# A change to a kernel

A Trainium2 kernel in raw Bass. Each change is traced through the code before it is run; then its result is given, and at the end why.

## The inputs

From the reference program:

~~~python
D_MODEL = 1024
BATCH = 1
SEQ = 256
DEPTH = 2
CHUNK = 64
RET_HEADS = 4
RET_DK = 128
RET_DV = 256
CA_HEADS = 8
CA_DH = 64
CA_LEFT_CHUNKS = 8
REL_CLIP = 256
DA_HEADS = 4
DA_DH = 64
Q_BLOCK = 128
FFN_HIDDEN = -(-8 * D_MODEL // (3 * 256)) * 256
ROPE_THETA = 10000.0
LN_EPS = 1e-5
NEG_INF = -1e30
DEEPNORM_ALPHA = (2.0 * DEPTH) ** 0.25
DEEPNORM_BETA = (8.0 * DEPTH) ** -0.25
N_BRANCHES = 3
RET_QK_W = RET_HEADS * RET_DK
RET_V_W = RET_HEADS * RET_DV
CA_W = CA_HEADS * CA_DH
DA_QK_W = 2 * DA_HEADS * DA_DH
DA_V_W = DA_HEADS * 2 * DA_DH
IN_WIDTHS = (RET_QK_W, RET_QK_W, RET_V_W, RET_V_W, CA_W, CA_W, CA_W, DA_QK_W, DA_QK_W, DA_V_W, N_BRANCHES * D_MODEL)
IN_IS_VALUE = (False, False, True, False, False, False, True, False, False, True, False)
IN_TOTAL = sum(IN_WIDTHS)
PLE_DIM = 256
D_FF = 2752
M_HEADS = 4
M_HEAD_DIM = 256
M_WIDTH = M_HEADS * M_HEAD_DIM
M_CHUNK = 64
CONV_K = 4
A_Q_HEADS = 16
A_KV_HEADS = 4
A_HEAD_DIM = 64
WINDOW = 128
EPS = 1e-6
def setup_inputs(seed=0):
    out = dict(first_inputs(seed))
    for name, value in second_inputs(seed + 1).items():
        if name != "x":
            out[name + "_2"] = value
    return out
def setup_inputs(seed=0):
    import zlib
    import numpy as np
    out = dict(_drawn_inputs(seed))
    spreads = {}
    factors = {'ret_norm_g': 8.0,
     'ca_rel_bias': 8.0,
     'da_lambda_q1': 8.0,
     'da_lambda_k1': 2.721,
     'da_lambda_q2': 7.694,
     'da_lambda_k2': 7.15,
     'da_norm_g': 8.0,
     'w_branch_b': 4.731,
     'b_merge': 8.0,
     'ffn1_norm_2': 3.943,
     'mix_norm_2': 3.29,
     'm_conv_b_2': 54.379,
     'm_igate_b_2': 200.0,
     'm_out_norm_2': 5.442,
     'a_q_norm_2': 8.0,
     'a_k_norm_2': 8.0,
     'a_sinks_2': 27.095,
     'ffn2_norm_2': 4.027,
     'ple_norm_2': 36.626}
    for name, (base, spread) in spreads.items():
        noise = np.random.default_rng([zlib.crc32(name.encode()), seed]).standard_normal(out[name].shape)
        drawn = base * np.exp(spread * noise) if base else spread * noise
        out[name] = __import__('jax').numpy.asarray(drawn.astype(out[name].dtype))
    for name, factor in factors.items():
        out[name] = (out[name] * factor).astype(out[name].dtype)
    return out
~~~

## The kernel

This version passes the check below. Parts that the changes do not touch are left out, as marked.

~~~python
import math
from contextlib import ExitStack
import concourse.bass as bass
import numpy as np
from concourse import mybir
F32 = mybir.dt.float32
F32R = mybir.dt.float32r
I32 = mybir.dt.int32
ALU = mybir.AluOpType
ACT = mybir.ActivationFunctionType
AXX = mybir.AxisListType.X
P = 128
S = 256
R = S // P
D = 1024
KT = D // P
# ... lines 17 to 25 stand in the diff
DH, DDH = 4, 64
# ... lines 27 to 32 left out
MH, MDH = 4, 256
CONV_K = 4
AH, AKV, ADH = 16, 4, 64
# ... lines 36 to 47 stand in the diff
        self.dst = dst
        self.first = first
        self.form = form
        self.g = g
        self.gate = gate
        self.h = h
        self.half = half
        self.heads = heads
        self.i = i
        self.j = j
        self.kept = kept
        self.kg = kg
        self.kind = kind
        self.kt0 = kt0
        self.last = last
        self.last_chunks = last_chunks
        self.lhs = lhs
        self.m = m
        self.made = made
        self.n = n
        self.new = new
        self.nk = nk
        self.nth = nth
        self.o = o
# ... lines 72 to 78 stand in the diff
        self.s = s
        self.scale = scale
        self.slot = slot
        self.src = src
        self.t = t
# ... lines 84 to 89 stand in the diff
    def __init__(self):
        self.steps = []
        self.units = []
        self.t = self.s = self.o = self.rows = self.roped = self.probs = self.n_gate = 0
        self.d = [0, 0]
        self.cc = {}
# ... lines 96 to 101 stand in the diff
    def next_t(self):
        self.t += 1
        return self.t - 1
    def next_s(self):
        self.s += 1
        return self.s - 1
    def next_o(self):
        self.o += 1
        return self.o - 1
    def unit(self, w, lhs, kt0, nk, n, pair, nth, first, last, after_t, form="rows"):
        u = len(self.units)
        self.units.append((w, kt0, nk, n))
        self.add("unit", u=u, lhs=lhs, kt0=kt0, nk=nk, n=n, pair=pair, nth=nth, first=first, last=last,
                 after_t=after_t, form=form)
        return u
# ... lines 117 to 128 stand in the diff
    def split_rows(src, dst, nkt, scale=1.0, rows=0, after_o=0):
        for r in range(R):
            for kg in range(0, nkt, 4):
                last = p.next_t()
                p.add("split", t=last, src=src, dst=dst, tile=r, kg=kg, scale=scale, rows=rows, after_o=after_o)
        return last
# ... lines 135 to 137 left out
    t_x = split_rows("x", "x", KT)
    p.add("lambda")
    q = {}
    for i, (name, c0, buf, off) in enumerate([
# ... lines 142 to 144 left out
        if name in ("rq", "rk"):
            q[name + "_rope"] = p.add("rope", of=q[name], src=buf, heads=RH, half=RDK // 2, table="ret", n=p.count("roped"))
# ... lines 147 to 162 stand in the diff
        if i >= 1:
# ... lines 164 to 175 stand in the diff
            p.add("ca_s", h=i, s=p.next_s(), after_t=t_c)
# ... lines 177 to 186 left out
    t_b = split_rows("cq", "ob", 4, after_o=o + 1)
    for src in ("dq", "dk"):
# ... lines 189 to 191 left out
    for i in range(DH + 2):
# ... lines 193 to 196 left out
        if 1 <= i <= DH:
            tt[i - 1] = p.next_t()
            p.add("probs_T", h=i - 1, t=tt[i - 1], of="da", n=i, slot=(2 * (i - 1)) % 4)
        if i >= 2:
# ... lines 201 to 214 stand in the diff
        p.add("resid", c=c, n=j, old=ALPHA, new=1.0)
    p.add("norm", which=0, rows=p.count("rows"))
# ... lines 217 to 220 left out
def plan_ffn(p, w_gate, w_up, w_down, width, up_at, t_x, old=1.0, new=0.5):
    nch = -(-width // 256)
    turned = None
    for c in range(nch + 1):
        if c < nch:
# ... lines 226 to 232 left out
            made = ch
        if c >= 1:
            pw = min(256, width - 256 * (c - 1))
            turned = p.next_t()
            p.add("split_act", t=turned, i=c - 1, width=pw, made=before)
        before = made
# ... lines 239 to 246 stand in the diff
    for j in range(2):
        p.add("resid", c=Step(u=ends[j], pair=j, nth=nth[j]), n=j, old=old, new=new)
def plan_block2():
    p = Plan()
    def split_rows(src, dst, nkt, scale=1.0, rows=0, after_o=0):
        for r in range(R):
            for kg in range(0, nkt, 4):
                last = p.next_t()
                p.add("split", t=last, src=src, dst=dst, tile=r, kg=kg, scale=scale, rows=rows, after_o=after_o)
        return last
# ... lines 257 to 259 left out
    def ffn(name, which):
        plan_ffn(p, name + "_w_gate", name + "_w_up", name + "_w_down", F2, None, rms(which))
# ... lines 262 to 329 stand in the diff
        p.add("resid", c=c, n=j, old=1.0, new=1.0)
    ffn("ffn2", 2)
# ... lines 332 to 341 stand in the diff
        self.nc, self.base, self.end = nc, base, end
    def at(self, name, offset, shape, dt=F32):
# ... lines 344 to 346 left out
        return self.nc.alloc_sbuf_tensor_at(name, list(shape), dt, offset=self.base + offset), offset + size
def build(nc, plan1, plan2, a):
    plans = [plan1, plan2]
    with ExitStack() as ctx:
        def sem(name):
            return ctx.enter_context(nc.semaphore(name))
        psum = [ctx.enter_context(nc.psum_tensor(f"bank{i}", [P, 512], F32)) for i in range(8)]
        DB, TB, SB, OB = psum[0:4], psum[4:6], psum[6], psum[7]
        w_loaded = [sem(f"w_loaded{i}") for i in range(NRAW)]
# ... lines 356 to 360 left out
        d_done = [sem(f"d_done{i}") for i in range(4)]
# ... lines 362 to 364 left out
        s_ready = sem("s_ready")
# ... lines 366 to 368 left out
        rows = sem("rows")
        roped = sem("roped")
        tanh_done = sem("tanh_done")
        maxed = sem("maxed")
        soft = sem("soft")
        mixed = sem("mixed")
        gates = sem("gates")
        silu = sem("silu")
# ... lines 377 to 387 stand in the diff
        squared = sem("squared")
        summed = sem("summed")
# ... lines 390 to 396 stand in the diff
        p_bias = sem("p_bias")
# ... lines 398 to 419 left out
        def buf(name, shape, dt=F32, at=None):
            nonlocal o
            if at is None:
                b[name], o = mem.at(name, o, shape, dt)
            else:
                b[name], end = mem.at(name, at, shape, dt)
                return end
        q0 = o
# ... lines 428 to 431 left out
        c0 = o
# ... lines 433 to 435 left out
        for n in ("dq", "dk", "dv"):
            buf(n, [P, R, 512])
# ... lines 438 to 443 stand in the diff
        buf("oc_l", [P, 4, S], F32R, at=end)
        end = buf("act_h", [P, 22, S], F32R, at=q0)
# ... lines 446 to 461 left out
        end = buf("ffn_s", [P, 2, R, 256], at=g0)
        buf("ffn_a", [P, 2, R, 256], at=end)
# ... lines 464 to 477 stand in the diff
        buf("aqT", [P, 8, S])
# ... lines 479 to 481 left out
        end = buf("ib", [P, R, MH, P], at=m_o0)
        buf("lfb", [P, R, MH, P], at=end)
        buf("Pn2", [P, 4, 384])
# ... lines 485 to 490 stand in the diff
        buf("gain", [P, 2, D])
# ... lines 492 to 506 left out
        rc, c1, v, y, tn = scr[:, 64:80], scr[:, 80:84], scr[:, 84:124], scr[:, 124:164], scr[:, 164:204]
# ... lines 508 to 531 left out
        for block_no, plan in enumerate(plans):
# ... lines 533 to 538 left out
            with nc.Fori(0, DEPTH) as layer:
                with nc.Block() as block:
# ... lines 541 to 553 left out
                        def link(ins):
                            chain[0] += 1
                            ins.then_inc(pool_chain, 1)
                            pool.wait_ge(pool_chain, chain[0])
# ... lines 558 to 614 left out
                    def _(act):
                        chain = [0]
                        def link(ins):
                            chain[0] += 1
                            ins.then_inc(act_chain, 1)
                            act.wait_ge(act_chain, chain[0])
# ... lines 621 to 643 left out
                        for st in steps:
# ... lines 645 to 688 left out
                            elif k in ("ca_s", "da_s"):
                                n = st.h if k == "ca_s" else st.g
                                act.wait_ge(maxed, n + 1 + (CH if k == "da_s" else 0))
# ... lines 692 to 696 left out
                                last.then_inc(soft, 1)
                            elif k == "probs_T":
                                act.wait_ge(t_ready[st.t % 2], st.t // 2 + 1)
# ... lines 700 to 706 stand in the diff
                                act.activation(lamv[:, 2:4], lamv[:, 0:2], ACT.Exp).then_inc(lam_exp, 1)
# ... lines 708 to 714 stand in the diff
                                    for bank in range(4):
                                        act.wait_ge(d_done[bank], st.last_chunks[bank // 2] + 1)
# ... lines 717 to 719 left out
                                if st.which < 3:
                                    act.wait_ge(rows, st.rows)
# ... lines 722 to 728 left out
                            elif k == "m_log":
                                act.wait_ge(logs, 1)
                                act.activation(lnf, absf, ACT.Exp, scale=-1.0).then_inc(logs, 1)
# ... lines 732 to 738 stand in the diff
                                act.wait_ge(unit_done, st.c.u + 1)
                                for r in range(R):
                                    bank = DB[2 * st.c.pair + r]
                                    link(act.activation(b["aqk"][:, r, 1024:1280], bank[:, 0:256], ACT.Copy))
                                    act.activation(b["av"][:, r, :], bank[:, 256:512], ACT.Copy)\
# ... lines 744 to 757 stand in the diff
                                last.then_inc(soft, 1)
# ... lines 759 to 761 left out
                            elif k == "m_pv":
                                act.wait_ge(o_ready, st.o + 1)
                                act.wait_ge(rec_done, st.h + 1)
                                for r in range(R):
                                    scale = rec2[:, 4 * r + st.h:4 * r + st.h + 1]
                                    link(act.activation(b["junk2"][:, :], OB[:, r * MDH:(r + 1) * MDH], ACT.Square, scale=scale,
                                                        accum_out=ss2[:, 2 * st.h + r:2 * st.h + r + 1]))
                                for r in range(R):
                                    scale = rec2[:, 4 * r + st.h:4 * r + st.h + 1]
# ... lines 771 to 773 left out
                            elif k == "m_fin":
                                act.wait_ge(rows, st.rows)
                                act.dma_start(b["gain"][:, 0, :], row("gain_ffn2")).then_inc(p_gain[0], 16)
                            elif k == "a_turn":
                                act.wait_ge(t_ready[st.t % 2], st.t // 2 + 1)
                                dst = b["akT"][:, :, :] if st.half == 2 else b["aqT"][:, 4 * st.half:4 * st.half + 4, :]
                                act.activation(dst[:, :, st.tile * P:st.tile * P + P],
# ... lines 781 to 787 stand in the diff
                                    last = act.activation(part, part, ACT.Exp, bias=nmx2[:, at:at + 1],
# ... lines 789 to 791 left out
                                last.then_inc(soft, 1)
# ... lines 793 to 798 left out
                    def _(dve):
                        chain = [0]
                        def link(ins):
                            chain[0] += 1
                            ins.then_inc(dve_chain, 1)
                            dve.wait_ge(dve_chain, chain[0])
# ... lines 805 to 823 left out
                        for st in steps:
# ... lines 825 to 856 left out
                                    dve.scalar_tensor_tensor(dst, b["gt"][:, st.j, r, :], 1.0, DB[bank][:, :], ALU.add,
                                                             ALU.mult).then_inc(d_done[bank], 1)
# ... lines 859 to 915 left out
                            elif k == "da_fin":
# ... lines 917 to 924 left out
                                last.then_inc(rows, 1)
                            elif k == "gate":
                                dve.wait_ge(unit_done, st.c.u + 1)
                                dve.wait_ge(p_gate, 16)
# ... lines 929 to 942 stand in the diff
                                    if st.b:
                                        dve.wait_ge(d_done[bank], st.c.nth + 1)
                                        last = dve.tensor_tensor(m, m, g, ALU.add)
                                        if st.rows and r == R - 1:
                                            last.then_inc(rows, 1)
                            elif k == "resid":
                                dve.wait_ge(unit_done, st.c.u + 1)
                                for r in range(R):
# ... lines 951 to 956 left out
                                    ins.then_inc(d_done[bank], 1)
                            elif k == "norm":
                                for bank in range(4):
                                    dve.wait_ge(d_done[bank], st.last_chunks[bank // 2] + 1)
                                dve.wait_ge(p_norm, 16 * (st.which + 1))
# ... lines 962 to 967 left out
                                for r in range(R):
# ... lines 969 to 972 left out
# ... lines 973 to 982 stand in the diff
                                slot, count = {0: (0, 1), 1: (1, 1), 2: (0, 3), 3: (1, 2)}[st.which]
                                dve.wait_ge(p_gain[slot], 16 * count)
# ... lines 985 to 987 left out
                                last.then_inc(rows, 1)
# ... lines 989 to 992 left out
                            elif k == "m_log":
                                dve.wait_ge(unit_done, st.c.u + 1)
                                dve.wait_ge(p_vec, 16)
                                for r in range(R):
                                    bank = 2 * st.c.pair + r
                                    dve.tensor_tensor(ifv[:, 8 * r:8 * r + 8], DB[bank][:, 0:8], b["vec2"][:, 144:152], ALU.add)\
                                       .then_inc(d_done[bank], 1)
# ... lines 1000 to 1008 left out
                            elif k == "conv":
                                dve.wait_ge(unit_done, st.c.u + 1)
                                dve.wait_ge(p_conv, 16)
                                for ct in range(2):
# ... lines 1013 to 1016 left out
                                    for back in (1, 2, 3):
                                        ins = dve.scalar_tensor_tensor(t[:, back:S], DB[bank][:, 0:S - back],
                                                                       w[:, 3 - back:4 - back], t[:, back:S], ALU.mult, ALU.add)
# ... lines 1020 to 1029 stand in the diff
                                last = dve.scalar_tensor_tensor(t, b["gt"][:, st.i % 2, :, 0:256], 1.0, t, ALU.add, ALU.mult)
                                last.then_inc(conv_out, 1)
                            elif k == "a_norm":
                                for r in range(R):
                                    dve.wait_ge(squared, r + 1)
                                    dve.tensor_reduce(ssq[:, 20 * r:20 * r + 20], b["sq"][:, :].rearrange(
                                        "p (h k) -> p h k", h=AH + AKV), AXX, ALU.add).then_inc(summed, 1)
# ... lines 1037 to 1039 left out
                            elif k == "m_gate":
# ... lines 1041 to 1047 stand in the diff
                                dve.wait_ge(s_ready, st.s + 1)
                                dve.wait_ge(p_bias, 16)
# ... lines 1050 to 1055 left out
                                                         0.0, ALU.add, ALU.max, mx2[:, h:h + 1]).then_inc(s_done, 1)
# ... lines 1057 to 1067 stand in the diff
                                    ins = dve.tensor_tensor_reduce(b["Pn"][:, h, part], SB[:, part], b["Pn"][:, h, part],
# ... lines 1069 to 1077 left out
                            elif k == "m_fin":
# ... lines 1079 to 1086 left out
                                last.then_inc(rows, 1)
                            elif k == "aa_s":
                                dve.wait_ge(s_ready, st.s + 1)
                                n = st.h
                                sink = b["vec2"][:, 128 + n:129 + n]
                                dve.tensor_tensor_reduce(b["Pn"][:, n % 4, 0:256], SB[:, 0:256], b["masks"][:, 1, :],
                                                         ADH ** -0.5, sink, ALU.add, ALU.max, mx2[:, 16 + n:17 + n])
                                dve.tensor_tensor_reduce(b["Pn"][:, n % 4, 256:384], SB[:, 256:384], b["masks"][:, 1, 128:256],
# ... lines 1095 to 1103 left out
                                ins.then_inc(maxed, 1)
                            elif k == "aa_out":
# ... lines 1106 to 1112 stand in the diff
                                for r in range(R):
                                    dst = b["aqk"][:, r, ADH * g:ADH * g + 256].rearrange("p (h n) -> p h n", h=4)
# ... lines 1115 to 1117 left out
                            elif k in ("merge2", "ple"):
                                dve.wait_ge(unit_done, st.c.u + 1)
                                for r in range(R):
# ... lines 1121 to 1142 stand in the diff
                                    dve.wait_ge(silu, 2 * st.m + r + 1)
                                    if st.width < 256:
                                        dve.memset(b["ffn_a"][:, st.i % 2, r, st.width:256], 0.0)
                                    dve.tensor_tensor(b["ffn_a"][:, st.i % 2, r, 0:st.width], b["ffn_s"][:, st.i % 2, r, 0:st.width],
                                                      DB[bank][:, st.width:2 * st.width], ALU.mult).then_inc(d_done[bank], 1)
                    @block.tensor
                    def _(pe):
# ... lines 1150 to 1153 left out
                        for st in steps:
                            k = st.kind
                            if k == "unit":
                                if st.first and st.nth:
                                    for r in range(R):
                                        pe.wait_ge(d_done[2 * st.pair + r], st.nth)
# ... lines 1160 to 1164 left out
                                lh, ll = split_of[st.lhs]
                                s = st.u % NS
                                if st.form == "features":
                                    for ct in range(2):
                                        out = DB[2 * st.pair + ct][:, 0:S]
                                        for kt in range(st.nk):
                                            at = kt * st.n + ct * P
                                            w_h, w_l = wh[:, s, at:at + P], wl[:, s, at:at + P]
                                            pe.matmul(out, w_h, lh[:, kt, :], start=kt == 0, stop=False)
                                            pe.matmul(out, w_h, ll[:, kt, :], start=False, stop=False)
                                            last = pe.matmul(out, w_l, lh[:, kt, :], start=False, stop=kt == st.nk - 1)
                                    last.then_inc(unit_done, 1)
                                    continue
                                for r in range(R):
                                    out = DB[2 * st.pair + r][:, 0:st.n]
                                    for i in range(st.nk):
                                        kt = st.kt0 + i
                                        h, lo = lh[:, kt, r * P:r * P + P], ll[:, kt, r * P:r * P + P]
                                        w_h, w_l = wh[:, s, i * st.n:(i + 1) * st.n], wl[:, s, i * st.n:(i + 1) * st.n]
# ... lines 1184 to 1187 left out
                            elif k in ("split", "split_act", "turn", "a_turn", "probs_T"):
# ... lines 1189 to 1191 left out
                                if k == "split":
                                    if st.rows:
                                        pe.wait_ge(rows, st.rows)
# ... lines 1195 to 1206 left out
                                        src = [b["aqk"][:, st.tile, (4 * st.half + i) * P:(4 * st.half + i + 1) * P] for i in range(4)]
# ... lines 1208 to 1355 left out
    rope = np.zeros((S, 2, 96), f)
    for d, at in ((RDK, 0), (DDH, RDK // 2)):
# ... lines 1358 to 1373 left out
    at = 0
# ... lines 1375 to 1392 left out
    last_chunks = [0, 0]
    o = 0
    for st in p.steps:
        if st.kind in ("split", "split_act"):
# ... lines 1397 to 1411 left out
        if st.kind in ("norm", "rms"):
# ... lines 1413 to 1415 left out
        if st.kind in ("ret_fin", "da_fin", "m_fin"):
# ... lines 1417 to 1453 left out
~~~

## The check

Each version is built for the chip and then run in the instruction-level simulator with its race detector on. The run must end, and the outputs must be finite and agree with the reference within bounds. A version can fail by a data race, a semaphore race, a deadlock, NaN or inf, wrong values, a read of memory that it has not written, or a refusal by the build. The simulator fills memory that was never written with NaN and refuses most reads of bytes that still belong to an earlier tile.

## Change 1, to the kernel above

~~~diff
--- before.py
+++ after.py
@@ -17,9 +17,9 @@
 DEPTH = 2
 CHUNK = 64
 NEG = -1e30
-UNIT = 2048
-NRAW = 3
-NS = 2
+UNIT = 1024
+NRAW = 6
+NS = 4
 RH, RDK, RDV = 4, 128, 256
 CH, CDH = 8, 64
 GH = 8
@@ -36,12 +36,13 @@
 WINDOW = 128
 PLE = 256
 class Step:
-    def __init__(self, after_t=None, b=None, c=None, dst=None, first=None, form=None, g=None,
-                 gate=None, h=None, half=None, heads=None, i=None, j=None, kept=None, kg=None,
-                 kind=None, kt0=None, last=None, last_chunks=None, lhs=None, m=None, made=None,
-                 n=None, new=None, nk=None, nth=None, o=None, of=None, off=None, old=None,
-                 after_o=None, pair=None, roped=None, rows=None, s=None, scale=None, slot=None,
-                 src=None, t=None, table=None, tile=None, u=None, which=None, width=None):
+    def __init__(self, after_o=None, after_t=None, b=None, c=None, dst=None, first=None, form=None,
+                 g=None, gate=None, h=None, half=None, heads=None, i=None, j=None, kept=None,
+                 kg=None, kind=None, kt0=None, last=None, last_chunks=None, lhs=None, m=None,
+                 made=None, n=None, new=None, nk=None, nth=None, o=None, of=None, off=None,
+                 old=None, pair=None, roped=None, rows=None, s=None, scale=None, slot=None,
+                 src=None, t=None, table=None, tile=None, u=None, use=None, which=None, width=None):
+        self.after_o = after_o
         self.after_t = after_t
         self.b = b
         self.c = c
@@ -72,7 +73,6 @@
         self.of = of
         self.off = off
         self.old = old
-        self.after_o = after_o
         self.pair = pair
         self.roped = roped
         self.rows = rows
@@ -84,6 +84,7 @@
         self.table = table
         self.tile = tile
         self.u = u
+        self.use = use
         self.which = which
         self.width = width
 class Plan:
@@ -96,6 +97,19 @@
     def add(self, kind, **kw):
         self.steps.append(Step(kind=kind, **kw))
         return self.steps[-1]
+    def begin(self):
+        kept, self.steps = self.steps, []
+        return kept
+    def weave(self, before, dense, side):
+        n, done, put = sum(st.kind == "unit" for st in dense), 0, 0
+        self.steps = before
+        for st in dense:
+            self.steps.append(st)
+            if st.kind == "unit":
+                done += 1
+                upto = len(side) * done // n
+                self.steps += side[put:upto]
+                put = upto
     def count(self, name):
         self.cc[name] = self.cc.get(name, 0) + 1
         return self.cc[name]
@@ -117,12 +131,12 @@
     def next_d(self, pair):
         self.d[pair] += 1
         return self.d[pair] - 1
-    def chunk(self, w, lhs, nkt, n, pair, after_t, kmax=None):
+    def chunk(self, w, lhs, nkt, n, pair, after_t, form="rows"):
         nth = self.next_d(pair)
-        per = UNIT // 512
+        per = UNIT // n
         groups = [(k, min(per, nkt - k)) for k in range(0, nkt, per)]
         for i, (k0, nk) in enumerate(groups):
-            u = self.unit(w, lhs, k0, nk, n, pair, nth, i == 0, i == len(groups) - 1, after_t)
+            u = self.unit(w, lhs, k0, nk, n, pair, nth, i == 0, i == len(groups) - 1, after_t, form)
         return Step(u=u, pair=pair, nth=nth)
 def plan_block1():
     p = Plan()
@@ -147,16 +161,19 @@
     for j in range(2):
         c = p.chunk(("w_in", [(2048 + 512 * j, 2560 + 512 * j)]), "x", KT, 512, j, t_x)
         p.add("ret_gate", c=c, j=j)
+    before = p.begin()
+    for base, names in ((3072, ("cq", "ck", "cv")), (4608, ("dq", "dk", "dv"))):
+        for i, name in enumerate(names):
+            c = p.chunk(("w_in", [(base + 512 * i, base + 512 * i + 512)]), "x", KT, 512, len(q) % 2, t_x)
+            q[name] = p.add("keep", c=c, dst=name, off=0)
+            if name in ("dq", "dk"):
+                q[name + "_rope"] = p.add("rope", of=q[name], src=name, heads=GH, half=DDH // 2, table="da",
+                                          n=p.count("roped"))
+    dense = p.begin()
     for src in ("rq", "rk"):
         for r in range(R):
             t_r = p.next_t()
             p.add("turn", t=t_r, src=src, dst="qT" if src == "rq" else "kT", tile=r, roped=q[src + "_rope"].n, kept=None)
-    def keep3(names, base, rope):
-        for i, name in enumerate(names):
-            c = p.chunk(("w_in", [(base + 512 * i, base + 512 * i + 512)]), "x", KT, 512, i % 2, t_x)
-            q[name] = p.add("keep", c=c, dst=name, off=0)
-            if rope and i < 2:
-                q[name + "_rope"] = p.add("rope", of=q[name], src=name, heads=GH, half=DDH // 2, table="da", n=p.count("roped"))
     for i in range(RH + 1):
         if i < RH:
             q["ret_s", i] = p.add("ret_s", h=i, s=p.next_s(), after_t=t_r)
@@ -164,12 +181,27 @@
             p.add("ret_pv", h=i - 1, s=q["ret_s", i - 1].s, o=p.next_o(), kept=(q["rv0"], q["rv1"]))
     p.add("ret_fin", rows=p.count("rows"))
     t_a = split_rows("rg", "oa", KT, rows=p.cc["rows"])
-    keep3(("cq", "ck", "cv"), 3072, False)
+    p.weave(before, dense, p.begin())
+    def gate(b, j, pair):
+        c0 = 6144 + b * D + 512 * j
+        c = p.chunk(("w_in", [(c0, c0 + 512)]), "x", KT, 512, pair, t_x)
+        p.add("gate", c=c, b=b, j=j, n=p.count("gates"))
+    def merge(b, j, w, lhs, nkt, t_l, pair):
+        c = p.chunk((w, [(512 * j, 512 * j + 512)]), lhs, nkt, 512, pair, t_l)
+        p.add("merge", c=c, b=b, j=j, n=2 * b + j + 1, rows=p.count("rows") if b == 2 and j == 1 else None)
+    before = p.begin()
+    for j in range(2):
+        gate(0, j, j)
+    for j in range(2):
+        merge(0, j, "w_branch_a", "oa", KT, t_a, j)
+    for b in (1, 2):
+        for j in range(2):
+            gate(b, j, j)
+    dense = p.begin()
     for src in ("cq", "ck"):
         for r in range(R):
             t_c = p.next_t()
             p.add("turn", t=t_c, src=src, dst="qT" if src == "cq" else "kT", tile=r, roped=None, kept=q[src])
-    keep3(("dq", "dk", "dv"), 4608, True)
     tt = {}
     for i in range(CH + 2):
         if i < CH:
@@ -201,14 +233,10 @@
             p.add("da_pv", h=i - 2, o=p.next_o(), t=tt[i - 2], kept=q["dv"])
     p.add("da_fin", rows=p.count("rows"))
     t_c2 = split_rows("dq", "oc", 4, rows=p.cc["rows"])
-    for b, (w, lhs, nkt, t_l) in enumerate((("w_branch_a", "oa", KT, t_a), ("w_branch_b", "ob", 4, t_b),
-                                             ("w_branch_c", "oc", 4, t_c2))):
+    p.weave(before, dense, p.begin())
+    for b, w, lhs, t_l in ((1, "w_branch_b", "ob", t_b), (2, "w_branch_c", "oc", t_c2)):
         for j in range(2):
-            c0 = 6144 + b * D + 512 * j
-            cg = p.chunk(("w_in", [(c0, c0 + 512)]), "x", KT, 512, 0, t_x)
-            p.add("gate", c=cg, b=b, j=j, n=p.count("gates"))
-            cp = p.chunk((w, [(512 * j, 512 * j + 512)]), lhs, nkt, 512, 1, t_l)
-            p.add("merge", c=cp, b=b, j=j, n=p.cc["gates"], rows=p.count("rows") if b == 2 and j == 1 else None)
+            merge(b, j, w, lhs, 4, t_l, j)
     t_m = split_rows("merged", "x", KT, scale=0.5, rows=p.cc["rows"])
     for j in range(2):
         c = p.chunk(("w_out", [(512 * j, 512 * j + 512)]), "x", KT, 512, j, t_m)
@@ -239,8 +267,8 @@
     kt = -(-width // P)
     nth = [p.next_d(0), p.next_d(1)]
     ends = [0, 0]
-    for k0 in range(0, kt, 4):
-        nk = min(4, kt - k0)
+    for k0 in range(0, kt, UNIT // 512):
+        nk = min(UNIT // 512, kt - k0)
         for j in range(2):
             ends[j] = p.unit((w_down, [(512 * j, 512 * j + 512)]), "act", k0, nk, 512, j, nth[j], k0 == 0,
                              k0 + nk == kt, turned)
@@ -262,68 +290,83 @@
     p.add("p_split")
     ffn("ffn1", 0)
     t_x = rms(1)
-    c = p.next_d(0)
-    u = p.unit(("w_in", [(4096, 4104)]), "x", 0, KT, 8, 0, c, True, True, t_x)
-    p.add("m_log", c=Step(u=u, pair=0, nth=c))
+    def kept_rows(name, c0, dst, off, pair):
+        c = p.chunk(("w_in", [(c0, c0 + 512)]), "x", KT, 512, pair, t_x)
+        q[name] = p.add("keep_kv" if name == "akv" else "keep", c=c, dst=dst, off=off)
+    def convolved(i, pair):
+        c = p.chunk(("w_in", [(256 * i, 256 * i + 256)]), "x", KT, 256, pair, t_x, form="features")
+        p.add("conv", c=c, i=i)
+        q["conv", i] = c
     q = {}
-    for i in range(9):
-        if i < 8:
-            pair = (i + 1) % 2
-            nth = p.next_d(pair)
-            u = p.unit(("w_in", [(256 * i, 256 * i + 256)]), "x", 0, KT, 256, pair, nth, True, True, t_x, form="features")
-            q["conv", i] = p.add("conv", c=Step(u=u, pair=pair, nth=nth), i=i)
-        if i >= 1:
-            p.add("conv_silu", i=i - 1)
-    pair = 1
-    for i, (name, c0, dst, off) in enumerate([
-            ("aq0", 4104, "aqk", 0), ("aq1", 4616, "aqk", 512), ("akv", 5128, "aqk", 1024),
-            ("mv0", 2048, "mv", 0), ("mv1", 2560, "mv", 512)]):
-        c = p.chunk(("w_in", [(c0, c0 + 512)]), "x", KT, 512, (i + 1) % 2, t_x)
-        q[name] = p.add("keep_kv" if name == "akv" else "keep", c=c, dst=dst, off=off)
-        if name == "akv":
-            p.add("a_norm", kept=(q["aq0"], q["aq1"], q["akv"]))
+    c = p.chunk(("w_in", [(4096, 4104)]), "x", KT, 8, 0, t_x)
+    p.add("m_log", c=c)
+    for i, (name, c0, dst, off) in enumerate([("aq0", 4104, "aqk", 0), ("aq1", 4616, "aqk", 512),
+                                              ("akv", 5128, "aqk", 1024)]):
+        kept_rows(name, c0, dst, off, (i + 1) % 2)
+    p.add("a_norm", kept=(q["aq0"], q["aq1"], q["akv"]))
+    before = p.begin()
+    for i in range(4):
+        for k in range(2):
+            convolved(2 * i + k, k)
+            if i or k:
+                p.add("conv_silu", i=2 * i + k - 1, c=q["conv", 2 * i + k - 1])
+        if i < 2:
+            kept_rows(f"mv{i}", 2048 + 512 * i, "mv", 512 * i, 0)
+        else:
+            c = p.chunk(("w_in", [(3072 + 512 * (i - 2), 3584 + 512 * (i - 2))]), "x", KT, 512, 0, t_x)
+            p.add("m_gate", c=c, j=i - 2, which="gt_a")
+    p.add("conv_silu", i=7, c=q["conv", 7])
+    dense = p.begin()
+    for r in range(R):
+        for half in range(3):
+            t_a = p.next_t()
+            p.add("a_turn", t=t_a, tile=r, half=half)
+    tt = {}
+    def window_head(i):
+        if i < AH:
+            p.add("aa_s", h=i, s=p.next_s(), after_t=t_a)
+        if 1 <= i <= AH:
+            tt[i - 1] = p.next_t()
+            p.add("probs_T", h=i - 1, t=tt[i - 1], of="aa", n=i, slot=(i - 1) % 4)
+        if i >= 2:
+            h = i - 2
+            if h % 4 == 0:
+                q["o"] = p.next_o()
+            p.add("aa_pv", h=h, o=q["o"], t=tt[h], kept=q["akv"])
+            if h % 4 == 3:
+                p.add("aa_out", h=h, o=q["o"])
+    for i in range(AH + 2):
+        window_head(i)
+    t_a2 = split_rows("aqk", "ha", KT, after_o=q["o"] + 1)
+    p.weave(before, dense, p.begin())
+    before = p.begin()
+    gates2 = []
+    for of, which, c0 in (("hm", "gt", 5640), ("ha", "gt_a", 6664)):
+        for j in range(2):
+            cg = p.chunk(("w_in", [(c0 + 512 * j, c0 + 512 * j + 512)]), "x", KT, 512, j, t_x)
+            p.add("gate2", c=cg, of=of, which=which, j=j)
+            gates2.append(cg)
     for j in range(2):
-        c = p.chunk(("w_in", [(3072 + 512 * j, 3584 + 512 * j)]), "x", KT, 512, j, t_x)
-        p.add("m_gate", c=c, j=j)
-    tt = {}
+        cp = p.chunk(("w_branch_a", [(512 * j, 512 * j + 512)]), "ha", KT, 512, j, t_a2)
+        p.add("merge2", c=cp, gate=gates2[2 + j], which="gt_a", j=j, first=True)
+    dense = p.begin()
     for h in range(MH):
         p.add("m_arow", h=h, s=p.next_s())
     p.add("m_floor")
     for i in range(MH + 2):
         if i < MH:
             p.add("m_s", h=i, s=p.next_s())
-            s_of = p.s
         if 1 <= i <= MH:
             tt[i - 1] = p.next_t()
-            p.add("probs_T", h=i - 1, t=tt[i - 1], of="m", n=MH + i, slot=i - 1)
+            p.add("probs_T", h=i - 1, t=tt[i - 1], of="m", n=MH + AH + i, slot=i - 1)
         if i >= 2:
             p.add("m_pv", h=i - 2, o=p.next_o(), t=tt[i - 2], kept=(q["mv0"], q["mv1"]))
     p.add("m_fin", rows=p.count("rows"))
     t_m = split_rows("mo", "hm", KT, rows=p.cc["rows"])
-    for r in range(R):
-        for half in range(3):
-            t_a = p.next_t()
-            p.add("a_turn", t=t_a, tile=r, half=half)
-    for i in range(AH + 2):
-        if i < AH:
-            p.add("aa_s", h=i, s=p.next_s(), after_t=t_a)
-        if 1 <= i <= AH:
-            tt[i - 1] = p.next_t()
-            p.add("probs_T", h=i - 1, t=tt[i - 1], of="aa", n=MH + i, slot=(i - 1) % 4)
-        if i >= 2:
-            h = i - 2
-            if h % 4 == 0:
-                o = p.next_o()
-            p.add("aa_pv", h=h, o=o, t=tt[h], kept=q["akv"])
-            if h % 4 == 3:
-                p.add("aa_out", h=h, o=o)
-    t_a2 = split_rows("aqk", "ha", KT, after_o=o + 1)
-    for b, (w, lhs, t_l, c0) in enumerate((("w_branch_m", "hm", t_m, 5640), ("w_branch_a", "ha", t_a2, 6664))):
-        for j in range(2):
-            cg = p.chunk(("w_in", [(c0 + 512 * j, c0 + 512 * j + 512)]), "x", KT, 512, 0, t_x)
-            p.add("gate2", c=cg, j=j)
-            cp = p.chunk((w, [(512 * j, 512 * j + 512)]), lhs, KT, 512, 1, t_l)
-            p.add("merge2", c=cp, gate=cg, b=b, j=j, rows=p.count("rows") if b == 1 and j == 1 else None)
+    p.weave(before, dense, p.begin())
+    for j in range(2):
+        cp = p.chunk(("w_branch_m", [(512 * j, 512 * j + 512)]), "hm", KT, 512, j, t_m)
+        p.add("merge2", c=cp, gate=gates2[j], which="gt", j=j, first=False, rows=p.count("rows") if j == 1 else None)
     t_g = split_rows("merged", "x", KT, scale=0.5, rows=p.cc["rows"])
     for j in range(2):
         c = p.chunk(("w_out", [(512 * j, 512 * j + 512)]), "x", KT, 512, j, t_g)
@@ -332,10 +375,10 @@
     t_p = rms(3)
     for j in range(2):
         cg = p.chunk(("ple_gate_w", [(512 * j, 512 * j + 512)]), "x", KT, 512, 0, t_p)
-        p.add("gate2", c=cg, j=j)
+        p.add("gate2", c=cg, which="gt", j=j)
         nth = p.next_d(1)
         u = p.unit(("ple_proj_w", [(512 * j, 512 * j + 512)]), "p", 0, PLE // P, 512, 1, nth, True, True, None)
-        p.add("ple", c=Step(u=u, pair=1, nth=nth), gate=cg, j=j)
+        p.add("ple", c=Step(u=u, pair=1, nth=nth), gate=cg, which="gt", j=j)
     return p
 class Memory:
     def __init__(self, nc, base, end):
@@ -377,11 +420,9 @@
         lam_dot = sem("lam_dot")
         lam_exp = sem("lam_exp")
         bias_up = sem("bias_up")
-        normed = sem("normed")
         p_ready = sem("p_ready")
         logs = sem("logs")
         spread_out = sem("spread_out")
-        conv_done = sem("conv_done")
         conv_tanh = sem("conv_tanh")
         floored = sem("floored")
         rec_done = sem("rec_done")
@@ -390,7 +431,6 @@
         a_normed = sem("a_normed")
         sumsq = sem("sumsq")
         conv_out = sem("conv_out")
-        merged2_done = sem("merged2_done")
         p_emb = sem("p_emb")
         p_gain = [sem(f"p_gain{i}") for i in range(2)]
         p_conv = sem("p_conv")
@@ -438,6 +478,7 @@
         buf("ret_o", [P, R, D], at=q0)
         end = buf("oa_h", [P, KT, S], F32R, at=q0)
         buf("oa_l", [P, KT, S], F32R, at=end)
+        buf("gt_c", [P, 2, R, 512], at=q0)
         end = buf("ob_h", [P, 4, S], F32R, at=c0 + 4096)
         buf("ob_l", [P, 4, S], F32R, at=end)
         end = buf("oc_h", [P, 4, S], F32R, at=e0 + 4096)
@@ -464,14 +505,13 @@
         buf("junk", [P, 256])
         o1, o = o, q0
         buf("mT", [P, 16, S])
-        mv0 = o
         buf("mv", [P, R, D])
         buf("mo", [P, R, D])
         buf("aqk", [P, R, 1280])
         buf("av", [P, R, 256])
         end = buf("hm_h", [P, KT, S], F32R, at=q0)
         buf("hm_l", [P, KT, S], F32R, at=end)
-        end = buf("ha_h", [P, KT, S], F32R, at=mv0)
+        end = buf("ha_h", [P, KT, S], F32R, at=o)
         buf("ha_l", [P, KT, S], F32R, at=end)
         buf("akd", [P, R, AKV, 2, ADH])
         buf("sq", [P, 1280], at=o)
@@ -485,6 +525,7 @@
         buf("PT2", [P, 2, 384])
         g0 = o
         buf("gt2", [P, 2, R, 512])
+        buf("gt_a", [P, 2, R, 512])
         end = buf("ffn_s2", [P, 2, R, 256], at=g0)
         buf("ffn_a2", [P, 2, R, 256], at=end)
         buf("merged2", [P, R, D])
@@ -700,7 +741,7 @@
                                 act.activation(b["PT"][:, st.h % 2, :], TB[st.t % 2][:, 0:384], ACT.Copy)\
                                    .then_inc(t_done[st.t % 2], 1)
                             elif k == "norm" and st.which == 0:
-                                act.wait_ge(normed, 1)
+                                act.wait_ge(rows, st.rows)
                                 act.dma_start(b["ln"][:, :, :].rearrange("p h n -> p (h n)"), row("ln2")).then_inc(p_norm, 16)
                             elif k == "lambda":
                                 act.wait_ge(lam_dot, 1)
@@ -708,7 +749,7 @@
                             elif k == "gate":
                                 for r in range(R):
                                     act.wait_ge(d_done[2 * st.c.pair + r], st.c.nth + 1)
-                                g = b["gt"][:, st.j, :, :]
+                                g = b["gt_c" if st.b == 2 else "gt"][:, st.j, :, :]
                                 act.activation(g, g, ACT.Tanh, scale=0.5).then_inc(gates, 1)
                             elif k == "rms":
                                 if st.which:
@@ -732,7 +773,8 @@
                                 act.wait_ge(logs, 2)
                                 act.activation(lnf, lnf, ACT.Ln, bias=1.0).then_inc(logs, 1)
                             elif k == "conv_silu":
-                                act.wait_ge(conv_done, st.i + 1)
+                                for ct in range(2):
+                                    act.wait_ge(d_done[2 * st.c.pair + ct], st.c.nth + 1)
                                 act.activation(b["gt"][:, st.i % 2, :, 0:256], b["mT"][:, 2 * st.i:2 * st.i + 2, :], ACT.Tanh,
                                                scale=0.5).then_inc(conv_tanh, 1)
                             elif k == "keep_kv":
@@ -744,14 +786,13 @@
                                        .then_inc(d_done[2 * st.c.pair + r], 1)
                             elif k == "m_gate" or k == "gate2":
                                 act.wait_ge(unit_done, st.c.u + 1)
-                                if k == "gate2":
-                                    if st.n > 2:
-                                        act.wait_ge(merged2_done, st.n - 2)
-                                for r in range(R):
-                                    act.activation(b["gt"][:, st.j, r, :], DB[2 * st.c.pair + r][:, :], ACT.Tanh,
+                                if st.of == "hm":
+                                    act.wait_ge(conv_out, 8)
+                                for r in range(R):
+                                    act.activation(b[st.which][:, st.j, r, :], DB[2 * st.c.pair + r][:, :], ACT.Tanh,
                                                    scale=0.5).then_inc(d_done[2 * st.c.pair + r], 1)
                             elif k == "m_arow":
-                                act.wait_ge(maxed, st.h + 1)
+                                act.wait_ge(maxed, AH + st.h + 1)
                                 for r in (1, 0):
                                     part = b["Pn"][:, st.h, 0:256] if r else b["Pn"][:, st.h, 256:384]
                                     last = act.activation(part, part, ACT.Exp, bias=nmx2[:, 4 * r + st.h:4 * r + st.h + 1])
@@ -781,7 +822,7 @@
                                                TB[st.t % 2][:, :].rearrange("p (k n) -> p k n", k=4), ACT.Copy)\
                                    .then_inc(t_done[st.t % 2], 1)
                             elif k == "aa_s":
-                                act.wait_ge(maxed, MH + st.h + 1)
+                                act.wait_ge(maxed, st.h + 1)
                                 for r in (1, 0):
                                     part = b["Pn"][:, st.h % 4, 0:256] if r else b["Pn"][:, st.h % 4, 256:384]
                                     at = 16 * r + st.h
@@ -929,14 +970,14 @@
                                 at = st.b * D + st.j * 512
                                 for r in range(R):
                                     bank = 2 * st.c.pair + r
-                                    dve.tensor_tensor(b["gt"][:, st.j, r, :], DB[bank][:, :], b["b_merge"][:, at:at + 512],
+                                    dve.tensor_tensor(b["gt_c" if st.b == 2 else "gt"][:, st.j, r, :], DB[bank][:, :], b["b_merge"][:, at:at + 512],
                                                       ALU.add).then_inc(d_done[bank], 1)
                             elif k == "merge":
                                 dve.wait_ge(unit_done, st.c.u + 1)
                                 dve.wait_ge(gates, st.n)
                                 for r in range(R):
                                     bank = 2 * st.c.pair + r
-                                    g = b["gt"][:, st.j, r, :]
+                                    g = b["gt_c" if st.b == 2 else "gt"][:, st.j, r, :]
                                     m = b["merged"][:, r, st.j * 512:(st.j + 1) * 512]
                                     dve.scalar_tensor_tensor(m if st.b == 0 else g, g, 1.0, DB[bank][:, :], ALU.add,
                                                              ALU.mult).then_inc(d_done[bank], 1)
@@ -973,10 +1014,6 @@
                                     if r < R - 1:
                                         link(last)
                                 last.then_inc(rows, 1)
-                                if st.which == 0:
-                                    dve.wait_ge(rows, st.rows)
-                                    link(dve.tensor_copy(tn[:, 0:1], tn[:, 0:1]))
-                                    dve.tensor_copy(tn[:, 0:1], tn[:, 0:1]).then_inc(normed, 1)
                             elif k == "rms":
                                 dve.wait_ge(sumsq, 2 * st.n)
                                 rs = rsqrt(R, ss2[:, 0:R], 1.0 / D, EPS)
@@ -1020,10 +1057,6 @@
                                         if back < 3:
                                             link(ins)
                                     ins.then_inc(d_done[bank], 1)
-                                for ct in range(2):
-                                    dve.wait_ge(d_done[2 * st.c.pair + ct], st.c.nth + 1)
-                                link(dve.tensor_copy(tn[:, 0:1], v[:, 0:1]))
-                                dve.tensor_copy(tn[:, 0:1], v[:, 0:1]).then_inc(conv_done, 1)
                             elif k == "conv_silu":
                                 dve.wait_ge(conv_tanh, st.i + 1)
                                 t = b["mT"][:, 2 * st.i:2 * st.i + 2, :]
@@ -1041,7 +1074,7 @@
                                 dve.wait_ge(p_gain[0], 32)
                                 for r in range(R):
                                     dve.wait_ge(d_done[2 * st.c.pair + r], st.c.nth + 1)
-                                    link(dve.scalar_tensor_tensor(b["mo"][:, r, 512 * st.j:512 * st.j + 512], b["gt"][:, st.j, r, :],
+                                    link(dve.scalar_tensor_tensor(b["mo"][:, r, 512 * st.j:512 * st.j + 512], b["gt_a"][:, st.j, r, :],
                                                                   1.0, b["gain"][:, 0, 512 * st.j:512 * st.j + 512], ALU.add,
                                                                   ALU.mult))
                             elif k == "m_arow":
@@ -1057,11 +1090,11 @@
                                 dve.wait_ge(s_done, st.s + 1)
                                 dve.tensor_scalar(nmx2[:, h:h + 5:4], mx2[:, h:h + 5:4], -1.0, None, ALU.mult).then_inc(maxed, 1)
                             elif k == "m_floor":
-                                dve.wait_ge(maxed, MH)
+                                dve.wait_ge(maxed, AH + MH)
                                 dve.tensor_tensor(fl, nb, nmx2[:, 0:8], ALU.add).then_inc(floored, 1)
                             elif k == "m_s":
                                 dve.wait_ge(s_ready, st.s + 1)
-                                dve.wait_ge(soft, st.h + 1)
+                                dve.wait_ge(soft, AH + st.h + 1)
                                 h = st.h
                                 for r in (1, 0):
                                     part = slice(0, 256) if r else slice(256, 384)
@@ -1106,7 +1139,7 @@
                                 dve.wait_ge(o_ready, st.o + 1)
                                 g = st.h - 3
                                 r3 = rc[:, 0:8].rearrange("p (r h) -> p r h", r=R)
-                                dve.wait_ge(soft, MH + st.h + 1)
+                                dve.wait_ge(soft, st.h + 1)
                                 link(dve.tensor_tensor(r3, sm2.rearrange("p (r h) -> p r h", r=R)[:, :, g:g + 4],
                                                        es.rearrange("p (r h) -> p r h", r=R), ALU.add))
                                 link(dve.reciprocal(rc[:, 0:8], rc[:, 0:8]))
@@ -1121,22 +1154,20 @@
                                     dve.wait_ge(d_done[2 * st.gate.pair + r], st.gate.nth + 1)
                                 for r in range(R):
                                     bank = 2 * st.c.pair + r
-                                    g = b["gt"][:, st.j, r, :]
+                                    g = b[st.which][:, st.j, r, :]
                                     cols = slice(st.j * 512, (st.j + 1) * 512)
-                                    first = k == "merge2" and st.b == 0
+                                    first = st.first
                                     dve.scalar_tensor_tensor(b["merged"][:, r, cols] if first else g, g, 1.0, DB[bank][:, :],
                                                              ALU.add, ALU.mult).then_inc(d_done[bank], 1)
                                     dve.wait_ge(d_done[bank], st.c.nth + 1)
                                     if k == "ple":
                                         link(dve.scalar_tensor_tensor(x[:, r, cols], g, 0.5, x[:, r, cols], ALU.mult, ALU.add))
-                                    elif st.b:
+                                    elif not first:
                                         last = dve.tensor_tensor(b["merged"][:, r, cols], b["merged"][:, r, cols], g, ALU.add)
                                         if st.rows and r == R - 1:
                                             last.then_inc(rows, 1)
                                         else:
                                             link(last)
-                                link(dve.tensor_copy(tn[:, 0:1], v[:, 0:1]))
-                                dve.tensor_copy(tn[:, 0:1], v[:, 0:1]).then_inc(merged2_done, 1)
                             elif k == "swiglu":
                                 for r in range(R):
                                     bank = 2 * st.c.pair + r
~~~

### Trace

1. Hunks in order.
- Constants: `UNIT` 2048 to 1024, `NRAW` 3 to 6, `NS` 2 to 4.
- `Step` gains `use`; `Plan` gains `begin` and `weave`.
- `chunk` takes `form`, and `per = UNIT // n`.
- Block 1: c/d projections woven with retention; gates and merge 0 woven with attention; `merge` gets `n=2 * b + j + 1`.
- `plan_ffn`: the down step becomes `UNIT // 512`.
- Block 2: the conv and `m_log` units go through `chunk`, window attention comes before mLSTM, and gates are split over `gt` and `gt_a`.
- Semaphores `normed`, `conv_done` and `merged2_done` are gone.
- Buffers: `gt_c` at `q0`, `ha_h` at `o`, new `gt_a`.
- ACT/DVE: waits rebased by `AH`, gate buffers renamed, dummy copies removed. No hunk touches the tensor engine block.

2. Slot sizes. Weights use 2 x 2048 = 4 x 1024 elements, and raw slots 3 x 2048 = 6 x 1024. Both totals are unchanged. A unit must satisfy nk*n <= 1024. A 512-wide chunk over `KT` tiles has per = 2, so four units of 1024. `m_log` has n = 8, per = 128, so one unit of 64. `ple_proj_w` has 2 x 512 = 1024, which fits. The down projection has nk = 2, which fits. The 192-wide tail would give n = 384 and per = 2, which is 768. The lines that call it are left out.

3. `weave`. With n units in dense, `upto = len(side) * done // n` reaches len(side) at the last unit, so nothing is dropped. Multi-unit chunks may have side steps between their units. The side steps use TB, SB and OB, while dense units use DB, so an open accumulation group in DB is not touched. `features` and `rows` groups on one pair are separated by the `st.first and st.nth` wait.

4. Conv units. The call is now `p.chunk(("w_in", [(256 * i, 256 * i + 256)]), "x", KT, 256, pair, t_x, form="features")`. With n = 256, per = 1024 // 256 = 4 and `groups` = [(0,4),(4,4)]. There are two units: the first has kt0=0, nk=4, first=True, last=False; the second has kt0=4, nk=4, first=False, last=True. Before the change there was one unit with kt0=0 and nk=8. Does the tensor engine's branch handle a second group? It reads `for kt in range(st.nk):`, then `pe.matmul(out, w_h, lh[:, kt, :], start=kt == 0, stop=False)`. Neither `st.kt0`, `st.first` nor `st.last` appears.

5. By hand for conv 0, ct = 0. Unit one: kt = 0..3 multiplies weights 0..3 by x tiles 0..3. kt = 0 starts the group and kt = 3 stops it. Unit two: its slot holds weight rows of tiles 4..7, because `self.units.append((w, kt0, nk, n))` carries kt0 = 4 to the loader. The loop again runs kt = 0..3, so it reads `lh[:, 0..3, :]`. The operands are W[4..7] against x[0..3]. At kt = 0 `start` is true, so the bank is overwritten; the Trainium skill's PSUM page says a starting matmul clears the bits and overwrites the data. The first unit's sum is lost.

6. The bank at the end holds sum of W[4+k]^T x[k] for k = 0..3, where the reference has the sum of W[k]^T x[k] for k = 0..7. The rows branch uses `kt = st.kt0 + i`, so only features is affected. All eight convs (middle i = 4, last i = 7) have the same two groups. The values are finite: every operand is written, since x tiles 0..3 exist and each slot is filled. The DVE conv waits `unit_done` for the second unit, `c.u`, so it reads this wrong sum in order. mT feeds the mLSTM q and k, hence `mo`, `merged` and the output.

7. Does something fail earlier? `gt_c` lies on `oa_h` (8192 bytes each). DVE gate b=2 writes after `unit_done` of a unit that the tensor engine issues after merge 0's units. Matmuls complete in program order, so the `oa` reads are over.

8. `gt` reuse: gate(1,0) sits on pair 0 after merge(0,0), and its first unit waits that merge's `d_done`. The gates count runs 1..6 in plan order, matching 2b+j+1, so merge(2,1) waits 6. These close.

9. Conv silu: ACT now waits `d_done` of both banks at nth+1. It writes `gt[:, i%2]`. DVE's silu i-2 stands ahead of conv i in the DVE queue, which is strict FIFO, so conv 2's increments follow the read by silu 0. `gt_a`: m_gate 1 is read by DVE before silu 7, and gate2 "hm" waits `conv_out` 8 before ACT goes on to "ha". Ordered.

10. `ha_h` and `ha_l` from `o` run 16384 bytes, over akd and the aqT area. Its split waits `after_o=q["o"] + 1`, after the last window matmuls. The tensor engine is past aqT by then.

11. Counts: with window first, maxed goes 1..16, then 17..20 for m_arow, and ACT waits `AH + st.h + 1`. m_floor waits 20. The semaphore that `probs_T` waits on for "m" (n = 4 + 16 + i) stands in omitted lines, as does the value of `m_o0` for `ib` and `lfb`. Those could hold a hang or an overlap, and are not decided here. The SBUF total with 8 KiB more for `gt_a` cannot be formed.

12. Weighing: the conv fault is certain on every schedule and silent as to ordering; the unit counts and waits around it remain satisfiable. It changes the whole mLSTM branch with half the contraction missing and the rest mispaired, though normalisation keeps it finite. The `mix_norm_2`, `m_conv_b_2` and `m_out_norm_2` inputs are scaled up, so the branch should weigh visibly. Rival outcomes rest only on unseen lines. The forecast is finite, wrong outputs.

Verdict before the run: it gives wrong values (chance of passing: 3 in 100).

### Result

The version failed with a data race.

~~~text
RaceCondition: Single-core race (core 0)
READ(masks_125) without proper synchronization with prior op WRITE(masks_125) that updates p_bias to 16, but this READ only waited on p_bias >= 0 since its last clear or decrement (32 increments before that are not counted). The prior op is SDMA packets on HWDGE queue of Activation (qActDynamicHW) engines 0,1,2,3,4,5,6,7,8,9,10,11,12,13,14,15 (#19 on engine 0).
Prior Instruction I-8002 : ACT DMACopy out=[dt.float32@masks_125_set:[[768, 128], [1, 768]]] in=[dt.float32@in_masks_set:[[768, 128], [1, 768]]] queue=qActDynamicHW mode=Copy oob_is_err=True cce_op=AluOpType.bypass single_packet=False ant_dge_precooked=True  update:S[p_bias]+=16
Current Instruction I-9676 : DVE TENSOR_TENSOR_REDUCE_ADD_MAX wait:S[s_ready]>=1 out=[dt.float32@Pn2_112_set:[[1536, 128], [1, 256]], dt.float32@sc2_127_set+56:[[384, 128], [1, 1]]] in=[dt.float32@bank6_set:[[512, 128], [1, 256]], dt.float32@masks_125_set+256:[[768, 128], [1, 256]], dt.float32@vec2_120_set+128:[[152, 128], [1, 1]], 0.125] isa_opcode=174 verify=True op_name=TENSOR_TENSOR_REDUCE_ADD_MAX rd1_en=True subdim=0 shape=CustomDveShape.TTSS imm2=0.0 row=2 perf_max=0 stateful=False 
~~~

## Trying a fix

The message is a read after a write. DVE's `aa_s` reduction of `bank6` with `masks` columns 256 to 511 waits only for `s_ready` >= 1. The write is ACT's load I-8002, which raises `p_bias` to 16. The 32 uncounted increments predate the clear. Before the change, DVE passed `dve.wait_ge(p_bias, 16)` in an mLSTM branch, likely `m_arow`, ahead of every `aa_s`. The change puts `window_head` first, so nothing orders the load before the read. The repair must supply that wait in `aa_s`, the first reader; the old wait may stay. `vec2` is covered by `m_log`'s `p_vec` wait. The convolution fault of steps 4 to 6 is mended too: the features loop needs `st.kt0`, `st.first` and `st.last`.

~~~diff
--- before.py
+++ after.py
@@ -1122,4 +1122,5 @@
                                 dve.wait_ge(s_ready, st.s + 1)
                                 n = st.h
+                                dve.wait_ge(p_bias, 16)
                                 sink = b["vec2"][:, 128 + n:129 + n]
                                 dve.tensor_tensor_reduce(b["Pn"][:, n % 4, 0:256], SB[:, 0:256], b["masks"][:, 1, :],
@@ -1199,10 +1200,12 @@
                                     for ct in range(2):
                                         out = DB[2 * st.pair + ct][:, 0:S]
-                                        for kt in range(st.nk):
-                                            at = kt * st.n + ct * P
+                                        for i in range(st.nk):
+                                            kt = st.kt0 + i
+                                            at = i * st.n + ct * P
                                             w_h, w_l = wh[:, s, at:at + P], wl[:, s, at:at + P]
-                                            pe.matmul(out, w_h, lh[:, kt, :], start=kt == 0, stop=False)
+                                            pe.matmul(out, w_h, lh[:, kt, :], start=st.first and i == 0, stop=False)
                                             pe.matmul(out, w_h, ll[:, kt, :], start=False, stop=False)
-                                            last = pe.matmul(out, w_l, lh[:, kt, :], start=False, stop=kt == st.nk - 1)
+                                            last = pe.matmul(out, w_l, lh[:, kt, :], start=False,
+                                                             stop=st.last and i == st.nk - 1)
                                     last.then_inc(unit_done, 1)
                                     continue
~~~

The new wait asks for the same 16 that the old one did, and the load does not depend on window attention, so the race closes without a deadlock. The features loop now pairs weight tiles 4 to 7 with x tiles 4 to 7 in one accumulation group. No space or semaphore count changes. The remaining risk is a fault behind this one in block 2: the reordered `ib` and `lfb` region, or reuse of `gt` and `gt_a`. Chance of passing: 73 in 100.

The patched version passed the check.

The pass confirms that the two hunks together satisfy the check; neither ran alone, and the patched version was not run on a chip. The patch cures the race and keeps the weave and unit sizes. The wait stands in all 16 heads, where the first would do; the repeats ask for a count already reached and add no order. The try calls `m_arow` only likely, but the printed code settles it: the hunk that ends with `elif k == "m_arow":` is followed in the kernel by `dve.wait_ge(s_ready, st.s + 1)` and `dve.wait_ge(p_bias, 16)`. The steps around ACT's load of `masks` are left out, so that the load does not depend on window attention rests on the run, which ended.

## Why change 1 failed

The rule, from the message: a read of DMA-written bytes must be ordered after that DMA's completion, as by a wait on that DMA's completion semaphore. The Trainium skill's DMA page says the same: only the full 16 means that all data has landed. Before the change, DVE program order protected `aa_s`, since the wait in `m_arow` came first. A chip has the same missing order and could read what those bytes held before the load (not run).

The `features` loop is a second fault in the code, behind the earlier stop. When a contraction is split over units, each unit must index x from its own first tile, and only the first may start the group.

The trace in hindsight. Step 11 stopped short. Its `maxed` counts for window-first order are right, but it never asked which waits the moved `aa_s` had inherited from steps now behind it. Listing the DMA-filled operands of `aa_s` would have shown `masks` with no wait on its load in `aa_s` or in a DVE step now ahead of it. Step 12 then said that the waits stay satisfiable and that rival outcomes rest only on unseen lines; satisfiable is not sufficient, and this rival was printed.

Steps 4 to 6 hold, but that fault is not what the check met first. Step 9's order for `gt_a` also holds: silu 7 follows `m_gate` 1 on DVE, so the `conv_out` 8 wait orders ACT's later "ha" write after that read.

To carry over. When steps are reordered within one engine's stream, list each DMA-loaded operand of the step that now comes first and find a wait on that load's semaphore that is ordered before the read: in the step itself, in an earlier step of the same engine, or on another engine whose later signal the step waits for. A wait held only in a step now later no longer protects it.
